# A change to a kernel

A Trainium2 kernel in raw Bass. Each change is traced through the code before it is run; then its result is given, and at the end why.

## The inputs

From the reference program:

~~~python
D_MODEL = 1024
BATCH = 1
SEQ = 1024
DEPTH = 2
DEC_BATCH = 1
DEC_SEQ = 64
PAST_LEN = 1024
CHUNK = 64
D_MIX = D_MODEL
A_WIDTH = D_MIX // 2
A_BLOCKS = 8
A_BLOCK_W = A_WIDTH // A_BLOCKS
CONV_W = 4
LRU_C = 8.0
B_HEAD_DIM = 64
B_WIDTH = D_MIX // 4
B_HEADS = B_WIDTH // B_HEAD_DIM
IDX_HEADS = 8
IDX_DIM = 32
TOPK_MAX = 256
C_HALF = 32
C_HEAD_DIM = 2 * C_HALF
C_WIDTH = D_MIX // 4
C_HEADS = C_WIDTH // C_HEAD_DIM
Q_BLOCK = 128
EPS = 1e-6
IN_SIZES = (A_WIDTH, A_WIDTH, B_WIDTH, B_WIDTH, B_WIDTH, B_WIDTH, IDX_HEADS * IDX_DIM, IDX_DIM, IDX_HEADS,
            C_WIDTH, C_WIDTH, C_WIDTH, C_WIDTH)
D_IN = sum(IN_SIZES)
kernel_name = 'hybrid_rglru_dsa_diffattn_stream_step'
~~~

The reference program's inputs, by name, type and shape:

~~~text
x_prompt: float32 [1, 1024, 1024]
x_sample: float32 [1, 64, 1024]
cache_a_conv: float32 [2, 1, 3, 512]
state_a_h: float32 [2, 1, 512]
cache_b_k: float32 [2, 1, 1024, 4, 64]
cache_b_v: float32 [2, 1, 1024, 4, 64]
cache_b_kidx: float32 [2, 1, 1024, 32]
cache_c_k: float32 [2, 1, 1024, 4, 64]
cache_c_v: float32 [2, 1, 1024, 4, 64]
norm_pre: float32 [2, 1024]
norm_post: float32 [2, 1024]
w_in: float32 [2, 1024, 3368]
w_out: float32 [2, 1024, 1024]
a_conv_w: float32 [2, 4, 512]
a_conv_b: float32 [2, 512]
a_rg_w: float32 [2, 8, 64, 64]
a_rg_b: float32 [2, 512]
a_in_w: float32 [2, 8, 64, 64]
a_in_b: float32 [2, 512]
a_lambda: float32 [2, 512]
c_lam_q1: float32 [2, 32]
c_lam_k1: float32 [2, 32]
c_lam_q2: float32 [2, 32]
c_lam_k2: float32 [2, 32]
c_subln: float32 [2, 64]
~~~

## The kernel

This version passes the check below. Parts that the changes do not touch are left out, as marked.

~~~python
import concourse.bass as bass
from concourse import mybir
from contextlib import ExitStack
DEPTH = 2
P = 128
DM = 1024
KT = DM // P
NPR, NSA = 1024, 64
N = NPR + NSA
NT = 9
SAMPLE = NT - 1
PAST = 1024
AW = 512
AJ = AW // P
# ... lines 15 to 26 left out
UW = 256
# ... lines 28 to 31 left out
RING = 2
# ... lines 33 to 35 left out
def rows(t):
    return P if t < SAMPLE else NSA
def width(t):
    return P * (t + 1) if t < SAMPLE else PAST + NSA
# ... lines 40 to 50 left out
SCORED = [t for t in range(NT) if width(t) > TOPK]
SC0, _at = {}, 0
for _t in SCORED:
    SC0[_t] = _at
    _at += width(_t)
SCW = _at
IXW = SCW // 2 + N
ORDER = [7, SAMPLE, 6, 0, 1, 2, 3, 4, 5]
BITS = 31
SPLITS = [6, 2, BITS - 8]
SHARED = 10
ACT_TILES = [6, 7, SAMPLE]
DVE_TILES = [t for t in SCORED if t not in ACT_TILES]
# ... lines 64 to 76 stand in the diff
ATT = [(t, kind, h) for t in ORDER for kind in "CB" for h in range(units_of(t, kind))]
NTH = [ORDER.index(t) for t, _, _ in ATT]
FIRST = [NTH.index(n) for n in range(NT)] + [len(ATT)]
FIRST_B = [FIRST[n] + 4 for n in range(NT)]
def maps_of(i):
    t, kind, _ = ATT[i]
    return 2 if kind == "C" and t != SAMPLE else 1
def last_map(n, kind):
    i = (FIRST_B[n] if kind == "C" else FIRST[n + 1]) - 1
    return ("qk", i, maps_of(i) - 1)
def proj_steps(t):
    return KT if t == SAMPLE else 2 * KT
# ... lines 89 to 92 left out
def schedule():
    units = ATT
    steps = []
    waiting = []
    finish = []
    hold = [FIRST[ORDER.index(SAMPLE) + 1] + FIRST_PROJ]
    begun = [0]
    def scores(i):
# ... lines 101 to 103 left out
        return [[("qk", i, m)] + ([("qk2", i, m)] if units[i][0] == SAMPLE else []) + [("exp", i, m)]
                for m in range(maps_of(i))]
    def take(i, most):
        new = []
        while waiting and most and i >= hold[0]:
            n, q = waiting.pop(0)
            new.append(("proj", n, q))
            most -= 1
            if q == proj_steps(ORDER[n]) - 1:
                new.append(("square", n))
                late = 2 if mix_place(n + 1) == mix_place(n) else 1
                finish.append((i + 1, n))
                if late == 2:
                    hold[0] = i + 2
        return new
    steps += sum(scores(0), []) + LAST_ROWS
    for i, (t, kind, h) in enumerate(units):
        nk = -(-width(t) // P)
        groups = [("tr", i, g) for g in range(-(-nk // 4))]
        rows_now = [("rows", finish.pop(0)[1])] if finish and finish[0][0] <= i else []
        quota = QUOTA.get(t, 0)
        pv = [("pv", i - 1)] if i else []
        div = [("div", i - 1)] if i else []
        n = NTH[i]
        ytr = []
        if i - FIRST[n] == YTR + 1 and n:
            ytr = [("ytr", n - 1)]
            waiting += [(n - 1, q) for q in range(proj_steps(ORDER[n - 1]))]
        nxt = scores(i + 1)
        one, two = (nxt + [[], []])[:2]
        own = [("comb", i)]
# ... lines 135 to 165 stand in the diff
    steps += new + [("rows", NT - 1)]
    return steps
def front():
    def mm(u, s, p):
        return [("mm", u, s, p, k) for k in range(KT)]
    steps = [("xt", 0), ("xt", 1), ("xt", 2)] + mm("iq", 0, 0) + [("xt", 3)] + mm("iq", 1, 0)
    steps += [("xt", 4), ("xt", 5)] + mm("iq", 0, 1) + [("xt", 6), ("xt", 7), ("xt", 8)] + mm("iq", 1, 1)
    steps += mm("iq", 0, 2) + mm("iq", 1, 2)
    for p in range(2):
        steps += mm("ik", 0, p)
# ... lines 176 to 184 left out
    steps += todo[:KT]
    todo = todo[KT:]
    steps += [("iw",), ("iqs", SCORED[0], 0), ("iqs", SCORED[0], 1)]
    credit = 0.0
    for t in SCORED:
        w = min(width(t), PAST)
        for h in range(HI):
            steps.append(("ix", t, h))
            credit += 0.25 + w / 960 - w / 2400
            if h in (3, 5) and t != SCORED[-1]:
                steps.append(("iqs", SCORED[SCORED.index(t) + 1], h // 4))
            while credit > 0.64 and todo:
                steps.append(todo.pop(0))
                credit -= 0.64
    steps.append(("ixr",))
    todo += [k for u in UNITS[6:10] for s in range(2) for p in range(3) for k in mm(u, s, p)]
    done = 0
    for k in todo:
        steps.append(k)
        if k[4] < KT - 1:
            continue
        done += 1
        steps += after_piece(done)
    for n, (u, g) in enumerate([(u, g) for u in UNITS[10:] for g in range(len(TMG))]):
        if ("tm", u, g) in LAST_ROWS:
            continue
        steps.append(("tm", u, g))
        steps += [("count", b) for b, at in enumerate(COUNTS_AT) if at == n]
    return steps
# ... lines 214 to 218 left out
PAD_C_AT = [FIRST_B[n] if ORDER[n] != SAMPLE else FIRST[n] + 1 for n in range(NT - 1)] + [None]
MAPS = [s for s in STEPS if s[0] == "qk"]
# ... lines 221 to 223 left out
XJOB = {k: n for n, k in enumerate([s for s in FRONT if s[0] in ("xt", "iw", "iqs", "ix", "ixr")])}
# ... lines 225 to 227 left out
TJOB = {k: n for n, k in enumerate([s for s in STEPS if s[0] in ("tr", "ytr")])}
COMBINED = [0 if maps_of(i) == 1 else sum(maps_of(k) == 2 for k in range(i + 1)) for i in range(len(ATT))]
def groups_of(i):
    return -(-(-(-width(ATT[i][0]) // P)) // 4)
def build(nc, x0, w_in, acst, gate_w, npost, w_out, ckT, kidxT, vcache,
# ... lines 233 to 238 left out
    with ctx:
# ... lines 240 to 251 left out
        r_xn, at_xn = region("r_xn", KT * N)
        r_qk, at_qk = region("r_qk", 8 * N)
        r_vg, at_vg = region("r_vg", NT * DM)
        r_ax, at_ax = region("r_ax", AJ * AXW)
        r_ag, at_ag = region("r_ag", AJ * N)
        r_ix, at_ix = region("r_ix", IXW)
        r_sc, at_sc = region("r_sc", SCW + 64)
        r_w, at_w = region("r_w", RING * KT * UW + 320)
# ... lines 260 to 266 left out
        chunk = sb("chunk", P, bf16)
# ... lines 268 to 271 left out
        sm = sb("sm", 256)
        smi = sb("smi", 32, i32)
        xnT = r_xn[:, :].rearrange("p (k n) -> p k n", k=KT)
        kTc = r_xn[:, 0:4 * PAST].rearrange("p (c n) -> p c n", c=4)
        vc = r_xn[:, 4 * PAST:8 * PAST].rearrange("p (k n) -> p k n", k=8)
        wo = r_xn[:, 0:KT * DM].rearrange("p (k n) -> p k n", k=KT)
        qk = r_qk[:, :].rearrange("p (c n) -> p c n", c=8)
# ... lines 279 to 281 left out
        xt = [r_vg[:, t * DM:(t + 1) * DM] for t in range(NT)]
        xsq = r_qk[:, 4 * N:4 * N + DM]
        rl = [r_vg[:, b * N:(b + 1) * N] for b in range(2)]
        ac = [r_vg[:, j * ACW:(j + 1) * ACW] for j in range(AJ)]
        tw = [r_vg[:, (AJ + j) * ACW:(AJ + j + 1) * ACW] for j in range(AJ)]
        tall = r_vg[:, AJ * ACW:2 * AJ * ACW]
        ax = [r_ax[:, j * AXW:(j + 1) * AXW] for j in range(AJ)]
# ... lines 289 to 291 left out
        ag = r_ag[:, :].rearrange("p (j n) -> p j n", j=AJ)
# ... lines 293 to 305 left out
        qb = [rounded("qb_" + b, 4 * P, at)[:, :].rearrange("p (g c n) -> p g c n", g=2, c=2)
              for b, at in (("hi", at_xn + 4 * KT * DM), ("lo", at_w + 4 * 3904))]
# ... lines 308 to 315 left out
        unsel = {t: ixh[:, SC0[t]:SC0[t] + width(t)] for t in SCORED}
        eqs = ixh[:, SCW:SCW + N]
        eqn = r_ix[:, :].bitcast(u16)[:, SCW + N:SCW + 2 * N]
        sc = {t: r_sc[:, SC0[t]:SC0[t] + width(t)] for t in SCORED}
        ex = [r_sc[:, b * N:(b + 1) * N] for b in range(4)]
        ring = [r_w[:, b * KT * UW:(b + 1) * KT * UW].rearrange("p (k n) -> p k n", k=KT) for b in range(RING)]
# ... lines 322 to 326 left out
        wg = r_res[:, :].rearrange("p (j g n) -> p j g n", j=AJ, g=2)
        res = r_res
        res2, gpost2 = (a[:, :].rearrange("p (s b) -> p s b", s=2) for a in (r_res, gpost))
        ssx, rsx = sm[:, 0:NT], sm[:, 16:16 + NT]
        iw = sm[:, 32:32 + NT * HI].rearrange("p (t h) -> p t h", t=NT)
        cnt, need = sm[:, 104:111], sm[:, 112:119]
        sp4, nsp8 = sm[:, 124:128], sm[:, 220:224]
        spt = sm[:, 128:144].rearrange("p (a j) -> p a j", a=4)
        lams = sm[:, 144:148]
        nlam = sm[:, 148:149]
        negm = sm[:, 152:156]
        den = sm[:, 156:160]
        rden = sm[:, 160:164]
        mixc = sm[:, 164:166]
        msc, rsc = sm[:, 168:172], sm[:, 172:176]
        sso, rso, sso2 = sm[:, 176:178], sm[:, 178:180], sm[:, 180:181]
        hl = sm[:, 184:192].rearrange("p (j g) -> p j g", j=AJ)
        cvl = sm[:, 192:216].rearrange("p (j g c) -> p j g c", j=AJ, g=2)
        lamp = sm[:, 216:217]
        v, smask, cb, kb = smi[:, 0:7], smi[:, 7:14], smi[:, 14:21], smi[:, 21:28]
        bits = sb("bits", 32, i32)
        limit, kbf, maskf = sm[:, 224:231], sm[:, 231:238], sm[:, 238:241]
        sti, maski = sm[:, 241:256].bitcast(i32), smi[:, 28:31]
# ... lines 350 to 358 left out
        def sem(name):
            s = ctx.enter_context(nc.semaphore(name))
            SEMS.append(s)
            return s
# ... lines 363 to 371 left out
        x_in = [sem("x_in%d" % t) for t in range(NT)]
        cst_in, wg_zero, wg_in = sem("cst_in"), sem("wg_zero"), sem("wg_in")
        w_ready = [sem("w_ready0"), sem("w_ready1")]
# ... lines 375 to 393 left out
        hl_ready = sem("hl_ready")
        sel_ready = sem("sel_ready")
        cand_ready, act_counted = sem("cand_ready"), sem("act_counted")
        lam_s, lam_e, lam_ready = sem("lam_s"), sem("lam_e"), sem("lam_ready")
        negm_ready, comb_ready = sem("negm_ready"), sem("comb_ready")
        yh_ready, y_ready = sem("yh_ready"), sem("y_ready")
        yT_ready = sem("yT_ready")
        sso_ready, rso_ready, res_ready = sem("sso_ready"), sem("rso_ready"), sem("res_ready")
        xres_in, half_out = sem("xres_in"), sem("half_out")
        cst_next, w_next = sem("cst_next"), sem("w_next")
# ... lines 404 to 410 stand in the diff
        diag_made = ctx.enter_context(nc.semaphore("diag_made"))
# ... lines 412 to 425 stand in the diff
                    ins = nc.vector.memset(sm[:, 224 + b:225 + b], float(2 ** (BITS - 1 - b)))
                ins.then_inc(bits_made, 1)
                dve.wait_ge(bits_made, 1)
                nc.vector.tensor_copy(bits[:, 0:BITS], sm[:, 224:224 + BITS]).then_inc(bits_made, 1)
                dve.wait_ge(setup, 4)
                idr = r_xn[:, 0:P]
                nc.vector.tensor_copy(idr, ident[:, :]).then_inc(setup, 1)
                dve.wait_ge(setup, 5)
                fold = r_xn[:, P:P + DI]
                nc.vector.tensor_tensor(fold, idr[:, 0:DI], idr[:, DI:2 * DI], ALU.add).then_inc(setup, 1)
                dve.wait_ge(setup, 6)
                nc.vector.tensor_tensor(fold, fold, idr[:, 2 * DI:3 * DI], ALU.add).then_inc(setup, 1)
                dve.wait_ge(setup, 7)
                nc.vector.tensor_tensor(fold, fold, idr[:, 3 * DI:4 * DI], ALU.add).then_inc(setup, 1)
                dve.wait_ge(setup, 8)
                for n, m in enumerate((selh, sell)):
                    nc.vector.memset(m[:, :].bitcast(f32), 0.0).then_inc(setup, 1)
                    dve.wait_ge(setup, 9 + 3 * n)
                    for g in (n, n + 2):
                        nc.vector.tensor_copy(m[:, DI * g:DI * (g + 1)], fold).then_inc(setup, 1)
            @block.gpsimd
            def _(pool):
                nc.gpsimd.memset(ident[:, :], 0.0).then_inc(setup, 1)
                nc.gpsimd.memset(diagm[:, :], 0.0).then_inc(setup, 1)
                nc.gpsimd.memset(mhalf[:, :], -0.5)
                nc.gpsimd.memset(chunk[:, :], 0.0).then_inc(setup, 1)
                pool.wait_ge(setup, 3)
                nc.gpsimd.memset(chunk[0:64, 64:128], 1.0)
                nc.gpsimd.affine_select(out=ident[:, :], in_=ident[:, :], compare_op=ALU.not_equal, fill=1.0,
                                        base=0, pattern=[[-1, P]], channel_multiplier=1).then_inc(setup, 1)
                nc.gpsimd.affine_select(out=diagm[:, :], in_=diagm[:, :], compare_op=ALU.not_equal, fill=MASKED,
                                        base=0, pattern=[[-1, P]], channel_multiplier=1).then_inc(diag_made, 1)
                nc.gpsimd.memset(diag2[:, :], 0.0).then_inc(diag_made, 1)
                pool.wait_ge(diag_made, 2)
                for h in range(2):
                    nc.gpsimd.tensor_copy(diag2[0:NSA, NSA * h:NSA * (h + 1)], diagm[0:NSA, 0:NSA])
        def on_slot(key, w=3 * BANK, r=P):
            slot = slot_ap[SLOT[key] % 2][0:r, :]
            if ATT[key[1]][0] != SAMPLE and SLOT[key] % 2:
                slot = slot[:, BANK:] if width(ATT[key[1]][0]) > BANK else ps[0:r, BANK:2 * BANK]
            return slot[:, 0:min(w, slot.shape[1])]
        def wait_filled(eng, key):
            n = SLOT[key]
            eng.wait_ge(filled[n % 2], n // 2 + 1)
# ... lines 470 to 509 left out
        def evac_pT(eng, copy, i, g):
            r, w = P, width(ATT[i][0])
# ... lines 512 to 522 left out
        def combine(dve, link, i, f):
            t, kind, h = ATT[i]
            r, w = P, width(t)
            vec = nc.vector
            for m in range(maps_of(i)):
                wait_drained(dve, ("qk", i, m))
            d = [den[0:r, (f + m) % 4:(f + m) % 4 + 1] for m in range(2)]
            rr = [rden[0:r, 2 * (i % 2) + m:2 * (i % 2) + m + 1] for m in range(2)]
            if kind == "B":
                link(vec.reciprocal(rr[0], d[0]))
                return
            if t == SAMPLE:
                link(vec.reciprocal(rr[0], d[0]))
# ... lines 536 to 547 stand in the diff
            vec = nc.vector
            dve.wait_ge(o_filled, i + 1)
            if n >= 2 and kind == "C" and h == 0:
                dve.wait_ge(t_filled, TJOB[("ytr", n - 2)] + 1)
            if kind == "C" and h == 0 and n >= 1:
                dve.wait_ge(y_ready, 2 * n - 1)
            col = (BW if kind == "C" else 0) + DC * h * (4 // units_of(t, kind))
            yy = yt[n % 2][0:r, col:col + DC]
            rr = rden[:, 2 * (i % 2):2 * (i % 2) + 1]
            if t < SAMPLE:
                vec.tensor_scalar(yy, obank[:, 0:DC], rr, None, ALU.mult).then_inc(o_drained, 1)
            elif kind == "C":
                link(vec.tensor_scalar(ysq[NSA:P, :], obank[NSA:P, 0:DC], rr[NSA:P, :], None, ALU.mult))
                link(vec.tensor_copy(ysq[0:NSA, :], ysq[NSA:P, :]))
                vec.scalar_tensor_tensor(yy, obank[0:NSA, 0:DC], rr[0:NSA, :], ysq[0:NSA, :], ALU.mult,
                                         ALU.add).then_inc(o_drained, 1)
            else:
                link(vec.tensor_scalar(ysq[NSA:P, :], obank[NSA:P, DC:2 * DC], rr[NSA:P, :], None, ALU.mult))
                link(vec.tensor_copy(yt[n % 2][0:NSA, col + DC:col + 2 * DC], ysq[NSA:P, :]))
                vec.tensor_scalar(yy, obank[0:NSA, 0:DC], rr[0:NSA, :], None, ALU.mult).then_inc(o_drained, 1)
# ... lines 568 to 571 left out
        for layer in range(DEPTH):
            x_from = y if layer else x0
            has_prev, has_next = layer > 0, layer + 1 < DEPTH
            base = 1 if has_prev else NT
            ended = None if has_next else ("rows", NT - 1)
            deferred = [("square", NT - 1), ("rows", NT - 1)] if has_next else []
            with nc.Block() as block:
                @block.sync
                def _(sp):
                    def load_next(t):
                        r0 = P * t
                        sp.dma_start(xt[t][0:rows(t), :], y[r0:r0 + rows(t), :]).then_inc(x_in[t], 16)
                    def load_unit(u):
                        if u >= RING:
                            wait_ring_filled(sp, UNIT_END[UNITS[u - RING]])
                        sp.dma_start(ring[u % RING], w_in[layer, u]).then_inc(w_ready[u % RING], 16)
                    if has_prev:
                        load_unit(1)
# ... lines 590 to 595 stand in the diff
                    for half in range(2):
                        hp = slice(64 * half, 64 * half + 64)
                        sp.dma_start(wg[hp, :, :, 64 * half:64 * half + 64], gate_w[layer, half])\
                          .then_inc(wg_in, 16)
                    load_unit(2)
                    sp.wait_ge(ikf_ready, 1)
                    sp.dma_start(o_ik[layer], ikf[0:DI, :]).then_inc(ik_stored, 16)
                    def keys_out(u):
                        for n, (uu, s, p) in enumerate(KPIECES):
                            if uu != u:
# ... lines 606 to 609 left out
                            sp.dma_start(o_k[layer, :, (2 if u == "ck" else 0) + s, c0:c0 + cn], kraw_st[b][:, 0:cn])\
# ... lines 611 to 633 left out
                    for u in range(3, len(UNITS)):
                        load_unit(u)
# ... lines 636 to 642 left out
                    sp.dma_start(kTc, ckT[layer]).then_inc(kc_in, 16)
                    sp.dma_start(vc, vcache[layer]).then_inc(kc_in, 16)
                    sp.wait_ge(cvl_done, AJ)
                    sp.dma_start(o_conv[layer], sm[:, 192:216]).then_inc(stored, 16)
                    sp.wait_ge(hl_ready, 1)
                    sp.dma_start(o_h[layer], sm[:, 184:192]).then_inc(stored, 16)
                    tokens_ready(sp)
                    for n, c in enumerate((0, 2)):
                        sp.dma_start(o_v[layer, n, 0:NPR].rearrange("(t p) n -> p t n", p=P),
                                     vg[:, 0:SAMPLE, c * BW:(c + 1) * BW]).then_inc(stored, 16)
                        sp.dma_start(o_v[layer, n, NPR:N], vg[0:NSA, SAMPLE, c * BW:(c + 1) * BW]).then_inc(stored, 16)
                    last = max(i for i, (t, _, _) in enumerate(ATT) if t == SAMPLE)
                    def finish(n):
                        t = ORDER[n]
                        r, r0 = rows(t), P * t
                        if n >= 1:
                            sp.wait_ge(res_ready, n)
                        sp.dma_start(xres[0:r, :], x_from[r0:r0 + r, :]).then_inc(xres_in, 16)
                    def store(n):
                        t = ORDER[n]
                        r, r0 = rows(t), P * t
                        sp.wait_ge(res_ready, n + 1)
                        sp.dma_start(y[r0:r0 + r, :], res[0:r, :]).then_inc(y_stored, 16)
                    if has_prev:
                        sp.wait_ge(carry_stored, 16)
                    sp.wait_ge(sel_ready, len(SCORED))
                    sp.dma_start(gpost, npost[layer]).then_inc(gpost_in, 16)
                    finish(0)
                    for s in STEPS:
                        if s[0] == "qk" and s[2] == 0:
                            n = NTH[s[1]]
                            if s[1] == PAD_C_AT[n] and n + 1 in STACKED:
# ... lines 675 to 683 stand in the diff
                                sp.wait_ge(res_ready, NT)
                                sp.dma_start(y[r0:r0 + P, 0:BANK], res[:, 0:BANK]).then_inc(y_stored, 16)
                                sp.wait_ge(end_ready, 1)
                                sp.dma_start(y[r0:r0 + P, BANK:DM], res[:, BANK:DM]).then_inc(y_stored, 16)
                                continue
                            store(s[1])
                            if s[1] + 1 < NT:
                                finish(s[1] + 1)
                        elif s == ("pv", len(ATT) - 1) and has_next:
                            sp.wait_ge(o_filled, len(ATT))
# ... lines 694 to 696 left out
                            sp.dma_start(ring[0], w_in[layer + 1, 0]).then_inc(w_next, 16)
                            sp.dma_start(cst[:, :], acst[layer + 1]).then_inc(cst_next, 16)
                            for t in EARLY_X[1]:
                                load_next(t)
                    if has_next:
# ... lines 702 to 704 left out
                    sp.wait_ge(y_stored, 16 * (NT - len(deferred) // 2 + (0 if has_next else 1)))
                    sp.wait_ge(stored, 16 * 6)
                    sp.wait_ge(ik_stored, 16)
                @block.gpsimd
                def _(pool):
                    steps = [0]
                    def link(ins):
                        steps[0] += 1
                        ins.then_inc(pool_step, 1)
                        pool.wait_ge(pool_step, steps[0])
# ... lines 715 to 740 left out
                    for j in range(AJ):
# ... lines 742 to 744 left out
                    for j in range(AJ):
# ... lines 746 to 752 left out
                    pool.wait_ge(gx_done, AJ)
                    pool.wait_ge(root_ready, 1)
                    for j in range(AJ):
                        nc.gpsimd.tensor_tensor(ac[j], ac[j], tw[j], ALU.mult).then_inc(u_ready, 1)
                    for j in range(AJ):
# ... lines 758 to 765 left out
                    pool.wait_ge(ya_ready, AJ)
# ... lines 767 to 792 left out
                    def pad_c(n):
                        t, r = ORDER[n], rows(ORDER[n])
                        cols = slice(P * t, P * t + r)
                        if t == SAMPLE:
                            wait_filled(pool, last_map(n - 1, "C"))
                            for g in range(4):
                                rg = slice(CHALF * g, CHALF * (g + 1))
                                ins = nc.gpsimd.tensor_copy(qsc[rg, g // 2, :, g % 2, :],
                                                            qk[rg, QK0["cq"]:QK0["cq"] + 2, cols])
# ... lines 802 to 810 left out
                        for g in range(4):
                            rg = slice(CHALF * g, CHALF * (g + 1))
                            nc.gpsimd.tensor_copy(qc[0][rg, g // 2, g % 2, :, 0:r],
                                                  qk[rg, QK0["cq"]:QK0["cq"] + 2, cols]).then_inc(qc_hi, 1)
                            pool.wait_ge(qc_hi, 4 * len(before) + g + 1)
                        for g in range(4):
                            rg = slice(CHALF * g, CHALF * (g + 1))
                            nc.gpsimd.tensor_tensor(qc[1][rg, g // 2, g % 2, :, 0:r],
                                                    qk[rg, QK0["cq"]:QK0["cq"] + 2, cols],
# ... lines 820 to 822 left out
                    def pad_b(n):
                        t, r = ORDER[n], rows(ORDER[n])
                        cols = slice(P * t, P * t + r)
                        if t == SAMPLE:
                            wait_filled(pool, last_map(n - 1, "B"))
                            for g in range(2):
                                rg = slice(DB * g, DB * (g + 1))
                                ins = nc.gpsimd.tensor_copy(qsb[rg, :, g, :], qk[rg, QK0["bq"]:QK0["bq"] + 2, cols])
# ... lines 831 to 839 left out
                        for g in range(2):
                            rg = slice(DB * g, DB * (g + 1))
                            nc.gpsimd.tensor_copy(qb[0][rg, g, :, 0:r],
                                                  qk[rg, QK0["bq"]:QK0["bq"] + 2, cols]).then_inc(qb_hi, 1)
                            pool.wait_ge(qb_hi, 2 * len(before) + g + 1)
                        for g in range(2):
                            rg = slice(DB * g, DB * (g + 1))
                            nc.gpsimd.tensor_tensor(qb[1][rg, g, :, 0:r], qk[rg, QK0["bq"]:QK0["bq"] + 2, cols],
# ... lines 848 to 852 left out
                    for s in STEPS:
                        if s[0] == "qk" and s[2] == 0:
# ... lines 855 to 857 left out
                            if s[1] == FIRST[n] and n:
# ... lines 859 to 861 left out
                        if s[0] == "pv":
# ... lines 863 to 882 left out
                            if has_next and s[1] == len(ATT) - 1:
                                for k, tt in enumerate(EARLY_X[0]):
                                    root_x(tt, base + k + 1)
                        elif s[0] == "square":
# ... lines 887 to 890 left out
                            if ORDER[n] == SAMPLE or (n == NT - 1 and not has_next):
# ... lines 892 to 896 left out
                        elif s[0] == "rows":
# ... lines 898 to 909 left out
                            if has_next and n == NT - 2:
                                for k, tt in enumerate(EARLY_X[1] + [NEXT_LATE]):
                                    root_x(tt, base + len(EARLY_X[0]) + k + 1)
                @block.scalar
                def _(act):
                    def square_x(t, n, src):
# ... lines 916 to 918 left out
                        nc.scalar.activation(xsq[0:r, :], src[0:r, :], ACT.Square,
                                             accum_out=ssx[0:r, t:t + 1]).then_inc(ss_ready, 1)
                    if has_prev:
                        b = (NT - 1) % 2
                        nc.scalar.activation(xsq.rearrange("p (s b) -> p s b", s=2), mixbs[mix_place(NT - 1)], ACT.Square,
                                             accum_out=sso[:, b:b + 1]).then_inc(carry_sso, 1)
                    else:
                        for t in range(NT):
                            act.wait_ge(x_in[t], 16)
                            square_x(t, t + 1, xt[t])
# ... lines 929 to 937 left out
                    def evac_fm(u, s, p):
# ... lines 939 to 970 left out
                        elif u in ("ck", "bk"):
# ... lines 972 to 976 left out
                            if u == "bk" and s == p == 0:
                                act.wait_ge(h_ready, 2 * AJ)
# ... lines 979 to 986 left out
                        else:
                            scale = {"cq": CHALF ** -0.5, "bq": DB ** -0.5}.get(u, 1.0)
                            ins = nc.scalar.activation(qk[:, QK0[u] + s, c0:c0 + cn], src, ACT.Copy, scale=scale)
                        drains_ring(ins, key)
                    def weights_out():
                        key = ("iw",)
                        wait_x_filled(act, key)
                        nc.scalar.activation(sm[:, 32:32 + SAMPLE * HI], on_x(key, SAMPLE * HI), ACT.Copy)
                        drains_x(nc.scalar.activation(sm[0:NSA, 32 + SAMPLE * HI:32 + NT * HI],
# ... lines 996 to 1006 left out
                    def relu_out(key, n):
# ... lines 1008 to 1016 left out
                        r, w = rows(t), min(width(t), PAST)
# ... lines 1018 to 1043 left out
                    def rows_out(u, g):
# ... lines 1045 to 1047 left out
                        if u == UNITS[10] and g == 0:
                            act.wait_ge(ya_ready, AJ)
# ... lines 1050 to 1069 left out
                    for s in FRONT:
                        if s[0] == "mm" and s[4] == KT - 1:
                            evac_fm(s[1], s[2], s[3])
                        elif s[0] == "root":
                            act.wait_ge(m2_ready, AJ)
# ... lines 1075 to 1090 left out
                    for s in STEPS:
                        if s in deferred:
                            continue
                        if s[0] == "exp":
                            i, m = s[1], s[2]
                            r, w = P, width(ATT[i][0])
                            c = nmap % 4
                            act.wait_ge(negm_ready, nmap + 1)
                            if i >= 2:
                                last = TJOB[("tr", i - 2, groups_of(i - 2) - 1)]
                                act.wait_ge(t_filled, last + 1)
                            ins = nc.scalar.activation(ex[2 * (i % 2) + m][0:r, 0:w], on_slot(("qk", i, m), w, r), ACT.Exp,
                                                       bias=negm[0:r, c:c + 1], accum_out=den[0:r, c:c + 1])
                            drains(ins, ("qk", i, m))
                            nmap += 1
                        elif s[0] == "tm":
                            rows_out(s[1], s[2])
                        elif s[0] == "tr" and ATT[s[1]][1] == "C":
                            i, g = s[1], s[2]
                            evac_pT(act, nc.scalar.copy, i, g)
                        elif s[0] == "ytr":
                            n = s[1]
                            t = ORDER[n]
                            r = rows(t)
                            act.wait_ge(t_filled, TJOB[s] + 1)
                            src = tbank.rearrange("p (c n) -> p c n", c=4)[:, :, 0:r]
                            dst = yT4[:, t, :, 1, :, 0:r]
                            nc.scalar.activation(dst, src.rearrange("p (a c) n -> p a c n", a=2), ACT.Copy)\
                              .then_inc(t_drained, 1)
                            if has_next and n == NT - 1:
                                for k, tt in enumerate(EARLY_X[1]):
                                    act.wait_ge(x_in[tt], 16 if has_prev else 32)
                                    square_x(tt, base + len(EARLY_X[0]) + k + 1, xt[tt])
                                act.wait_ge(res_ready, NT - 1)
                                square_x(NEXT_LATE, base + NT - 1, res)
                        elif s == ("div", len(ATT) - 1) and has_next:
                            for k, tt in enumerate(EARLY_X[0]):
                                act.wait_ge(x_in[tt], 16 if has_prev else 32)
                                square_x(tt, base + k + 1, xt[tt])
                        elif s[0] == "square":
                            n = s[1]
                            r = rows(ORDER[n])
                            halves = n == NT - 1 and not has_next
# ... lines 1134 to 1140 left out
                            if halves:
                                act.wait_ge(end_filled, 1)
                                nc.scalar.activation(mixsq2[:, 0, :], mixb[:, 0, :], ACT.Square,
                                                     accum_out=sso2[:, :])
                                act.wait_ge(mix_filled, n + 1)
                                nc.scalar.activation(mixsq2[:, 1, :], mixb[:, 1, :], ACT.Square,
                                                     accum_out=sso[:, n % 2:n % 2 + 1]).then_inc(sso_ready, 1)
                                continue
                            if ORDER[n] == SAMPLE:
                                act.wait_ge(y_stored, 16 * n)
                                nc.scalar.activation(res2[0:r, 1, :], mixb[NSA:P, 1, :], ACT.Copy).then_inc(half_out, 1)
                                nc.scalar.activation(mixsq2[0:r, 0, :], mixb[0:r, 0, :], ACT.Square,
                                                     accum_out=sso[0:r, n % 2:n % 2 + 1])
                                act.wait_ge(half_out, 1)
                                nc.scalar.activation(mixsq2[0:r, 1, :], res2[0:r, 1, :], ACT.Square,
                                                     accum_out=sso2[0:r, :]).then_inc(sso_ready, 1)
                                continue
                            nc.scalar.activation(mixsq2[0:r, :, :], mixb[0:r, :, :], ACT.Square,
                                                 accum_out=sso[0:r, n % 2:n % 2 + 1]).then_inc(sso_ready, 1)
                @block.vector
                def _(dve):
                    steps = [0]
                    def link(ins):
                        steps[0] += 1
                        ins.then_inc(dve_step, 1)
                        dve.wait_ge(dve_step, steps[0])
# ... lines 1167 to 1175 left out
                    lam = cst[:, C_LAM:C_LAM + AJ]
                    vec.scalar_tensor_tensor(spt[:, 0, :], lam, -1.0, lam, ALU.mult, ALU.max).then_inc(sp_e, 1)
                    def scale_x(t, n, src):
                        r = rows(t)
                        dve.wait_ge(rs_ready, n)
                        vec.tensor_scalar(xt[t][0:r, :], src[0:r, :], rsx[0:r, t:t + 1], None,
                                          ALU.mult).then_inc(xs_ready, 1)
                    if not has_prev:
                        scale_x(0, 1, xt[0])
                    for t in range(NT):
                        if not has_prev and t + 1 < NT:
                            scale_x(t + 1, t + 2, xt[t + 1])
# ... lines 1188 to 1195 left out
                        key = ("xt", t)
                        wait_x_filled(dve, key)
                        src = on_x(key, DM).rearrange("p (k n) -> p k n", k=KT)[:, :, 0:r]
                        g = cst[:, C_GPRE:C_GPRE + KT].unsqueeze(2).to_broadcast([P, KT, r])
# ... lines 1200 to 1206 left out
                    link(vec.reciprocal(q, q))
# ... lines 1208 to 1225 left out
                    for key in list(RINGJOB)[:2 * len(TOKENS) + 2]:
                        _, u, c, p = key
# ... lines 1228 to 1239 left out
                    for j in range(AJ):
# ... lines 1241 to 1247 left out
                    for t in SCORED:
                        r, w = rows(t), min(width(t), PAST)
# ... lines 1250 to 1274 left out
                    for j in range(AJ):
                        wait_unit(dve, "ax%d" % (j // 2), j % 2)
                        wcol = [cst[:, C_CONVW + AJ * k + j:C_CONVW + AJ * k + j + 1] for k in range(TAPS)]
# ... lines 1278 to 1284 left out
                    for t in SCORED:
                        if t != SAMPLE:
                            vec.memset(sc[t][0:64, width(t) - 64:width(t)], LOWEST)
# ... lines 1288 to 1298 left out
                    for c, t in enumerate(SCORED):
                        vec.memset(limit[:, c:c + 1], float(width(t) - TOPK * (2 if t in ACT_TILES else 1)))
# ... lines 1301 to 1332 left out
                    def settle():
                        va, sa = v[:, ND:NS], smask[:, ND:NS]
                        low, high, one, two, ca = (sti[:, 3 * q:3 * q + 3] for q in range(5))
# ... lines 1336 to 1339 left out
                        link(vec.tensor_tensor(one, low, carry, ALU.bitwise_and))
                        link(vec.tensor_tensor(low, low, m16, ALU.bitwise_and))
                        link(vec.tensor_tensor(high, va, mhi, ALU.bitwise_and))
                        link(vec.tensor_tensor(high, high, one, ALU.add))
                        link(vec.tensor_tensor(two, high, low, ALU.bitwise_or))
                        link(vec.tensor_tensor(cb[:, ND:NS], two, sa, ALU.bitwise_xor))
                        link(count(cb.bitcast(f32), ACT_TILES))
                        link(vec.tensor_scalar(ca, cnt[:, ND:NS], float(TOPK), -1.0, ALU.is_ge, ALU.mult))
                        link(vec.tensor_tensor(two, two, va, ALU.bitwise_xor))
                        link(vec.tensor_tensor(two, two, ca, ALU.bitwise_and))
                        link(vec.tensor_tensor(va, va, two, ALU.bitwise_xor))
# ... lines 1351 to 1354 left out
                    dve.wait_ge(decay_done, AJ)
                    dve.wait_ge(gx_done, AJ)
# ... lines 1357 to 1371 left out
                    dve.wait_ge(h_ready, 2 * AJ)
# ... lines 1373 to 1402 left out
                    for s in STEPS:
# ... lines 1404 to 1424 left out
                        elif s[0] == "rows" and s not in deferred:
# ... lines 1426 to 1429 left out
                            if n == 0:
                                dve.wait_ge(gpost_in, 16)
# ... lines 1432 to 1457 left out
                def _(pe):
# ... lines 1459 to 1490 left out
                    def unit_in(u):
                        n = UNITS.index(u)
                        loaded = n // RING + (0 if has_prev and n % RING == 0 else 1)
                        if loaded:
                            pe.wait_ge(w_ready[n % RING], 16 * loaded)
                        return ring[n % RING]
                    def channels(u, s, p, k):
                        key = ("fm", u, s, p)
                        w = ring[UNITS.index(u) % RING]
                        if u == "ik":
# ... lines 1501 to 1508 left out
                            if k == KT - 1:
# ... lines 1510 to 1512 left out
                        if k == 0:
                            unit_in(u)
                            wait_ring_free(key)
                            if u == "iq":
                                t = min(3 * p + 2, SAMPLE)
                                wait_x_drained(pe, ("xt", t))
                                wait_x_drained(pe, ("xt", t - 1))
                        ins = nc.tensor.matmul(on_ring(key, cn), w[:, k, P * s:P * (s + 1)],
                                               xnT[:, k, c0:c0 + cn], start=(k == 0), stop=(k == KT - 1))
                        if k == KT - 1:
# ... lines 1523 to 1543 left out
                    def index(t, h):
# ... lines 1545 to 1551 left out
                        for c0, b0, cn in even_pieces(min(width(t), PAST)):
# ... lines 1553 to 1572 left out
                    def token_rows(u, g):
# ... lines 1574 to 1577 left out
                        if t0 == SAMPLE:
                            for k in range(KT):
                                for j in range(2):
                                    ins = nc.tensor.matmul(on_ring(key)[NSA * j:NSA * (j + 1), 0:BW // 2],
                                                           xnT[:, k, NPR:N], w[:, k, BW // 2 * j:BW // 2 * (j + 1)],
                                                           start=(k == 0), stop=(k == KT - 1))
                            fills_ring(ins, key)
                            return
                        for t in range(t0, t1):
                            for k in range(KT):
                                ins = nc.tensor.matmul(on_ring(key)[:, BW * (t - t0):BW * (t - t0 + 1)],
                                                       xnT[:, k, P * t:P * (t + 1)], w[:, k, :],
                                                       start=(k == 0), stop=(k == KT - 1))
                        fills_ring(ins, key)
                    for s in FRONT:
                        if s[0] == "xt":
# ... lines 1594 to 1596 left out
                        elif s[0] == "iw":
                            head_weights()
                            pe.wait_ge(setup, 14)
# ... lines 1600 to 1620 left out
                    for s in STEPS:
                        if s[0] in ("qk", "qk2"):
                            i, m = s[1], s[2]
                            t, kind, h = ATT[i]
                            r, w = P, width(t)
                            if t == SAMPLE and not seen_sample:
                                pe.wait_ge(kc_in, 32)
                                seen_sample = True
                            parts = pieces(w)
                            if t == SAMPLE:
                                parts = parts[:1] if s[0] == "qk" else parts[1:]
                            s = ("qk", i, m)
# ... lines 1633 to 1650 left out
                            for c0, cn in parts:
# ... lines 1652 to 1667 left out
                                elif diag:
                                    ins = nc.tensor.matmul(out[:, cn - P:cn], diagm[:, :], chunk[:, :],
# ... lines 1670 to 1674 left out
                        elif s[0] == "tr":
                            i, g = s[1], s[2]
                            r, w = P, width(ATT[i][0])
# ... lines 1678 to 1682 left out
                            elif g == 0:
                                wait_drained(pe, ("qk", i, 0))
# ... lines 1685 to 1689 left out
                        elif s[0] == "pv":
                            i = s[1]
                            t, kind, h = ATT[i]
                            r, w = P, width(t)
# ... lines 1694 to 1708 left out
                        elif s[0] == "ytr":
# ... lines 1710 to 1718 left out
                        elif s[0] == "proj":
                            n, part = s[1], s[2]
# ... lines 1721 to 1723 left out
                            if part == 0:
                                if same_place(n):
                                    pe.wait_ge(mix_drained, same_place(n)[-1] + 1)
                                if mix_place(n) == 2:
                                    wait_drained(pe, MAPS[-1])
                                    wait_drained(pe, MAPS[-2])
                                if not same_place(n):
                                    wide = FIRST[ORDER.index(SAMPLE) + (1 if n == 0 else 2)] - 1
                                    wait_drained(pe, ("qk", wide, 0))
                                    wait_drained(pe, ("qk", wide - 1, 0))
                                pe.wait_ge(t_drained, TJOB[("ytr", n)] + 1)
# ... lines 1735 to 1740 stand in the diff
                                for j in range(2):
                                    ins = nc.tensor.matmul(mixb[NSA * j:NSA * (j + 1), j, :], yk,
                                                           wo[:, k, BANK * j:BANK * (j + 1)],
                                                           start=(k == 0), stop=(k == KT - 1))
                            else:
                                half = part // KT
                                ins = nc.tensor.matmul(mixb[:, half, :], yk, wo[:, k, BANK * half:BANK * (half + 1)],
                                                       start=(k == 0), stop=(k == KT - 1))
                            if part == proj_steps(t) - 1:
                                ins.then_inc(mix_filled, 1)
                            elif n == NT - 1 and part == KT - 1 and not has_next:
# ... lines 1752 to 1755 left out
def kernel(x_prompt, x_sample, cache_a_conv, state_a_h, cache_b_k, cache_b_v, cache_b_kidx, cache_c_k, cache_c_v,
           norm_pre, norm_post, w_in, w_out, a_conv_w, a_conv_b, a_rg_w, a_rg_b, a_in_w, a_in_b, a_lambda,
# ... lines 1758 to 1770 left out
    w = np.asarray(w_in).reshape(L, KT, P, at).transpose(0, 2, 1, 3)
# ... lines 1772 to 1775 left out
    for u in UNITS:
        if u == "ik":
            fill = np.zeros((L, P, KT, UW - P - HI), f)
# ... lines 1779 to 1782 left out
    def channels(a, n):
        return np.asarray(a).reshape(L, n, AJ, P).transpose(0, 3, 1, 2)
    buf = np.asarray(cache_a_conv).reshape(L, 3, AJ, P).transpose(0, 3, 2, 1)
    init = np.array([[0.8 - 0.6 * math.exp(-0.3 * l), 1.0 - (0.8 - 0.6 * math.exp(-0.3 * l))] for l in range(L)], f)
    lamv = np.concatenate([np.asarray(a) for a in (c_lam_q1, c_lam_k1, c_lam_q2, c_lam_k2)], axis=1)
    acst = np.concatenate([
# ... lines 1789 to 1791 left out
        np.asarray(norm_pre).reshape(L, KT, P).transpose(0, 2, 1),
# ... lines 1793 to 1795 left out
    gate_w = gate_w.reshape(L, AJ, 2, 2, 64, 64).transpose(0, 2, 4, 1, 3, 5)
    def heads_first(a):
        return np.asarray(a).reshape(L, PAST, 2, P).transpose(0, 3, 2, 1)
    arrays = {
        "x0": np.concatenate([np.asarray(x_prompt)[0], np.asarray(x_sample)[0]], axis=0),
        "w_in": w_units,
# ... lines 1802 to 1804 left out
        "w_out": np.asarray(w_out).reshape(L, KT, P, DM).transpose(0, 2, 1, 3),
# ... lines 1806 to 1811 left out
    outs = {"y": (N, DM), "o_k": (L, P, 4, N), "o_ik": (L, DI, N), "o_v": (L, 2, N, BW),
            "o_conv": (L, P, AJ * 2 * 3), "o_h": (L, P, AJ * 2)}
# ... lines 1814 to 1819 left out
    o_conv = o_conv.reshape(L, P, AJ, 2, 3).transpose(3, 0, 4, 2, 1).reshape(2, L, 1, 3, AW)
    o_h = o_h.reshape(L, P, AJ, 2).transpose(3, 0, 2, 1).reshape(2, L, 1, AW)
# ... lines 1822 to 1830 left out
~~~

## The check

Each version is built for the chip and then run in the instruction-level simulator with its race detector on. The run must end, and the outputs must be finite and agree with the reference within bounds. A version can fail by a data race, a semaphore race, a deadlock, NaN or inf, wrong values, a read of memory that it has not written, or a refusal by the build. The simulator fills memory that was never written with NaN and refuses most reads of bytes that still belong to an earlier tile.

## Change 1, to the kernel above

~~~diff
--- before.py
+++ after.py
@@ -64,13 +64,14 @@
 ND = len(DVE_TILES)
 NS = len(SCORED)
 COUNTS_AT = [3, 4, 4, 5, 6, 6, 7, 8, 8, 9]
-FIRST_PROJ = 3
+FIRST_PROJ = 1
 QUOTA = {0: 3, 1: 2, 2: 2, 3: 3, 4: 2, 5: 2, 6: 1}
 YTR = 2
 NARROW_MIX = (1, 3)
 LATE, NEXT_LATE = ORDER[-1], ORDER[-2]
 EARLY_X = [[0, 1, 2], [t for t in range(3, NT) if t not in ORDER[-2:]]]
 NARROW_END = 7
+FIRST_X = 3
 LAST_ROWS = [("tm", "cv", 3), ("tm", "cv", 4)]
 def units_of(t, kind):
     return 2 if (t, kind) == (SAMPLE, "B") else 4
@@ -135,31 +136,34 @@
         plain = t == SAMPLE or kind == "B"
         if len(groups) == 1:
             head = one[:-1] + ytr + one[-1:] + own if plain else own + one[:-1] + ytr + one[-1:]
-            steps += head + take(i, 1) + pv + two + take(i, quota - 1) + groups + div + rows_now
+            soon = rows_now if width(t) > 2 * P else []
+            steps += head + take(i, 1) + pv + soon + two + take(i, quota - 1) + groups + div
+            steps += [] if soon else rows_now
         elif t == SAMPLE:
             ahead = []
             if i + 2 < len(units) and maps_of(i + 1) == maps_of(i + 2) == 1:
                 ahead = scores(i + 2)[0]
-            steps += one[:-1] + ytr + one[-1:] + own + rows_now + two[:-1]
+            early = i == FIRST[n]
+            steps += one[:-1] + ytr + ([] if early else one[-1:]) + own + rows_now + two[:-1]
             if ahead and len(ahead) == 3:
-                steps += groups[:1] + ahead[:1] + groups[1:2] + ahead[1:2] + groups[2:] + pv + ahead[2:] + div
+                steps += groups[:1] + (one[-1:] if early else []) + ahead[:1] + groups[1:2] + ahead[1:2] + groups[2:] + pv + ahead[2:] + div
             elif ahead:
                 steps += groups[:1] + ahead[:1] + groups[1:2] + pv + groups[2:] + ahead[1:] + div
             else:
                 steps += groups[:1] + two[-1:] + pv + groups[1:] + div
         elif plain:
-            steps += one[:-1] + ytr + one[-1:] + own + take(i, 1) + groups[:1] + two + rows_now
-            steps += take(i, quota - 1) + pv + div + groups[1:]
+            steps += one[:-1] + ytr + one[-1:] + own + take(i, 1) + groups[:1] + two
+            steps += take(i, quota - 1) + pv + div + groups[1:] + rows_now
         else:
             steps += own + one[:-1] + ytr + two[:-1] + take(i, 1) + groups[:1] + rows_now + one[-1:] + two[-1:]
             steps += take(i, quota - 1) + pv + div + groups[1:]
     last = len(units)
     hold[0] = last
     steps += [("pv", last - 1), ("div", last - 1)]
-    while waiting:
+    while len(waiting) > 2:
         hold[0] = last
-        steps += take(last, 2 * KT)
-    steps += [("ytr", NT - 1)] + [("rows", n) for _, n in finish]
+        steps += take(last, len(waiting) - 2)
+    steps += [("ytr", NT - 1)] + take(last, 2) + [("rows", n) for _, n in finish]
     waiting += [(NT - 1, q) for q in range(proj_steps(ORDER[-1]))]
     hold[0] = last
     new = take(last, 2 * KT)
@@ -404,7 +408,8 @@
         end_filled, end_scaled, end_ready = sem("end_filled"), sem("end_scaled"), sem("end_ready")
         carry_sso, carry_rso, carry_mix = sem("carry_sso"), sem("carry_rso"), sem("carry_mix")
         carry_res, carry_stored = sem("carry_res"), sem("carry_stored")
-        kc_in, wo_in, gpost_in = sem("kc_in"), sem("wo_in"), sem("gpost_in")
+        kc_in, gpost_in = sem("kc_in"), sem("gpost_in")
+        wo_in, wo_in2 = sem("wo_in"), sem("wo_in2")
         stored, y_stored, ik_stored = sem("stored"), sem("y_stored"), sem("ik_stored")
         setup = ctx.enter_context(nc.semaphore("setup"))
         bits_made = ctx.enter_context(nc.semaphore("bits_made"))
@@ -412,14 +417,15 @@
         with nc.Block() as block:
             @block.sync
             def _(sp):
-                for t in range(NT):
-                    r0 = P * t
-                    sp.dma_start(xt[t][0:rows(t), :], x0[r0:r0 + rows(t), :]).then_inc(x_in[t], 16)
+                for t in range(FIRST_X):
+                    sp.dma_start(xt[t][:, :], x0[P * t:P * (t + 1), :]).then_inc(x_in[t], 16)
                     if t == 1:
                         sp.dma_start(cst[:, :], acst[0]).then_inc(cst_in, 16)
-                    if t == 2:
-                        sp.dma_start(ring[0], w_in[0, 0]).then_inc(w_ready[0], 16)
-                sp.dma_start(ring[1], w_in[0, 1]).then_inc(w_ready[1], 16)
+                sp.dma_start(ring[0], w_in[0, 0]).then_inc(w_ready[0], 16)
+            @block.scalar
+            def _(act):
+                act.wait_ge(setup, 3)
+                nc.scalar.activation(sm[64:P, 200:201], chunk[64:P, 0:1], ACT.Square)
             @block.vector
             def _(dve):
                 for b in range(BITS):
@@ -536,12 +542,12 @@
                 r1 = rr[0][NSA:P, :]
                 link(vec.tensor_tensor(r1, r1, nlam[NSA:P, :], ALU.mult))
                 return
-            vec.reciprocal(rr[0], d[0])
             link(vec.reciprocal(rr[1], d[1]))
             cf = mixc[0:r, i % 2:i % 2 + 1]
             link(vec.tensor_scalar(cf, d[0], rr[1], nlam[0:r, :], ALU.mult, ALU.mult))
             e0, e1 = ex[2 * (i % 2)][0:r, 0:w], ex[2 * (i % 2) + 1][0:r, 0:w]
             vec.scalar_tensor_tensor(e0, e1, cf, e0, ALU.mult, ALU.add).then_inc(comb_ready, 1)
+            link(vec.reciprocal(rr[0], d[0]))
         def divide(dve, i, link):
             t, kind, h = ATT[i]
             n, r = NTH[i], rows(t)
@@ -590,6 +596,11 @@
                         r0 = P * LATE
                         sp.wait_ge(carry_res, 1)
                         sp.dma_start(y[r0:r0 + P, :], res[:, :]).then_inc(carry_stored, 16)
+                    else:
+                        for t in range(FIRST_X, NT):
+                            r0 = P * t
+                            sp.dma_start(xt[t][0:rows(t), :], x0[r0:r0 + rows(t), :]).then_inc(x_in[t], 16)
+                        load_unit(1)
                     for g in range(4):
                         sp.dma_start(ikc[DI * g:DI * (g + 1), :], kidxT[layer]).then_inc(ikc_in, 16)
                     sp.wait_ge(wg_zero, 1)
@@ -675,9 +686,12 @@
                                 cross_c(n + 1)
                             if s[1] == FIRST[n] and n in STACKED[1:]:
                                 cross_b(n)
+                        elif s == ("qk2", last, 0):
+                            wait_filled(sp, ("qk", last, 0))
+                            sp.dma_start(wo[:, 0:AJ, :], w_out[layer, :, 0:AJ, :]).then_inc(wo_in, 16)
                         elif s == ("pv", last):
                             sp.wait_ge(o_filled, last + 1)
-                            sp.dma_start(wo, w_out[layer]).then_inc(wo_in, 16)
+                            sp.dma_start(wo[:, AJ:KT, :], w_out[layer, :, AJ:KT, :]).then_inc(wo_in2, 16)
                         elif s[0] == "rows" and s not in deferred:
                             if s == ended:
                                 r0 = P * LATE
@@ -1735,6 +1749,8 @@
                             if n == 0 and part == 0:
                                 pe.wait_ge(wo_in, 16)
                                 pe.wait_ge(ya_ready, AJ)
+                            if n == 0 and part == AJ:
+                                pe.wait_ge(wo_in2, 16)
                             k = part % KT
                             yk = ag[:, k, P * t:P * t + r] if k < AJ else yTb[k - AJ][t][:, 0:r]
                             if t == SAMPLE:
~~~

### Trace

1. The diff, hunk by hunk.
- Constants: `FIRST_PROJ` goes from 3 to 1, which sets the first `hold[0]`. `FIRST_X = 3` is new.
- `schedule()`: `rows` moves in the narrow and plain branches, one `exp` moves in the SAMPLE branch, and the tail keeps two `proj` steps until after `("ytr", NT - 1)`.
- Semaphores: `wo_in2` is added.
- Setup block: SP loads x tiles 0..2, `cst` and `ring[0]`. A ScalarE `Square` reads `chunk[64:P, 0:1]` and writes `sm[64:P, 200:201]`.
- `combine`: the reciprocal into `rr[0]` moves behind the `comb_ready` instruction and becomes linked.
- Layer block, SP: without a previous layer it loads x tiles 3..8 and unit 1.
- SP: `wo` is loaded in two halves, on `wo_in` and `wo_in2`.
- PE: `wo_in2` is awaited at n 0, part 4.

2. Unit numbers. Tile 7 has 8 units (0..7), SAMPLE has 4 C and 2 B (8..13), and each later tile has 8. So `FIRST` = 0, 8, 14, 22, 30, 38, 46, 54, 62, 70, and `last` on SP is 13.

3. Setup activation. Is `chunk` written before it is read? Pool increments `setup` on the memsets of `ident`, `diagm` and `chunk`. The fourth increment follows `pool.wait_ge(setup, 3)`, and DVE increments only after `wait_ge(setup, 4)`. So 3 means exactly those three memsets. Pool's next write is `chunk[0:64, 64:128]`, on other partitions. DVE's setup writes to `sm` start at column 224. Closed.

4. x loads and ring. `xt[3..8]` go to `r_vg` on `x_in[t]`, and ScalarE waits `x_in[t]` at 16 for each tile. `load_unit(1)` has `u < RING`, so it waits for nothing and adds 16 to `w_ready[1]`, the same count as the removed line. With `has_prev`, only the first branch loads it. Closed.

5. `wo` halves. `wo[:, 0:AJ, :]` is `r_xn` columns 0..4095, exactly `kTc` (4*1024). `wo[:, AJ:KT, :]` is 4096..8191, exactly `vc`. Can the first half overwrite keys still being read? SP waits for `filled` of ("qk", 13, 0), SAMPLE's last scores. PE rewrites `s` to that key for both `qk` and `qk2`, and matmuls complete in program order by the Trainium skill's TensorE page, so earlier key reads are finished. The second half keeps `o_filled >= 14`, after the last SAMPLE pv. The fill-increment lines are left out, but the key is the complete slot's.

6. `wo` readers. At n 0, part 0 PE waits `wo_in` 16 and reads k 0. At part 4 it waits `wo_in2` 16 and reads k 4..7. Parts run in order, so the second column half and later n are covered. `hold[0]` is now 14 + 1 = 15. `("pv", 13)` is emitted in trip 14, so SP issues both DMAs without needing a projection. For n 0, `wide` = 13, and the waits for qk 13 and 12 to drain remain. Closed.

7. `combine`. `cf` uses `d[0]` and `rr[1]`; the latter is linked. `rr[0]` has no use in `combine` for this path. `divide` reads it in a later step, after the linked reciprocal. DVE reads `d[0]` later than `comb_ready`. Its den slot is rewritten by the exp four maps on, which needs a later `negm_ready` from the same DVE queue, behind the link's wait. Closed.

8. SAMPLE `early`, trip 8. The order becomes qk 9, qk2 9, comb 8, qk 10's leading pieces as scheduled around tr(8,0), exp 9, tr(8,1). ScalarE evacuates tr(8,0) before exp 9. That transpose needs exp 8 and earlier work, not exp 9. qk 10 reuses exp 8's slot. The `negm` order and `nmap` order are unchanged. No cycle appears in the printed lines.

9. Moved `rows`. In trip 54 + x (tile 5, plain), `rows_now` is at the end. The matching `square` was emitted by `take` at least one trip earlier, since `finish` holds `i + 1`. With two successive projections in one place, `hold` is `i + 2`, past that `rows`. No reversal. The narrow-branch `soon` placement is also a whole trip after the square.

10. The tail. `("ytr", 7)` is emitted when `i - FIRST[8] == 3`, trip 65, and adds 16 proj steps of n 7. Tile 5 has `QUOTA` 2, so each of trips 65..69 takes at most 2, 10 in all. At least 6 steps of n 7 remain. The new loop `while len(waiting) > 2` empties to exactly two: (7, 14) and (7, 15). Then comes
`steps += [("ytr", NT - 1)] + take(last, 2) + [("rows", n) for _, n in finish]`.
`take` emits `("square", 7)` only after q 15. The new order is ytr 8, proj 7/14, proj 7/15, square 7, rows 7. `finish` is read after `take`, so rows 7 is present. Formerly square 7 stood before ytr 8.

11. Does any engine need rows 7 inside ytr 8? In layer 0 `has_next` is true. ScalarE's `ytr` branch, for n = NT - 1 = 8, writes `t_drained`, squares the `EARLY_X[1]` tiles, then executes
`act.wait_ge(res_ready, NT - 1)`
`square_x(NEXT_LATE, base + NT - 1, res)`.
The value is 8. SP's `store(n)` waits `res_ready, n + 1` before storing `res`, so 8 stands for rows 0..7 complete. `NEXT_LATE` is `ORDER[-2]`, tile n = 7, read out of `res`, which confirms that meaning.

12. Can rows 7 complete while ScalarE stands there? The sum of squares for n 7 comes from ScalarE's own `square` branch, which increments `sso_ready`. Tile n 7 is `ORDER[7]` = 4, neither SAMPLE nor the halves case, so it uses the last activation of that branch. `("square", 7)` is now behind ytr 8 in the loop `for s in STEPS`. `deferred` holds only square 8 and rows 8, so square 7 is not taken elsewhere. ScalarE's queue is strict FIFO. The Pool and DVE lines joining `sso_ready` to `rso_ready` and `res_ready` are mostly left out, but rows 7 scales by that statistic, and the only printed producer of it is this square.

13. The cycle: ScalarE waits `res_ready >= 8` inside ytr 8; that needs rows 7 on DVE; rows 7 needs the statistic of square 7; square 7 is later on ScalarE. `res_ready` stops at 7. PE itself can finish proj 7/15, since `t_drained` was incremented earlier, so nothing on PE breaks or causes the cycle. SP also stops in its `res_ready` wait for store 7.

14. Weighing. Steps 3 to 9 found no race in the printed lines. The cycle of steps 10 to 13 holds on every schedule in layer 0, before any final output can be compared. The forecast is a hang at the end of the first layer.

Verdict before the run: it deadlocks (chance of passing: 4 in 100).

### Result

The version deadlocked.

~~~text
DeadlockException: Deadlock detected!
simulate(): machine quiescent with 7 timeline(s) still parked — deadlock:
  Core 0: PL waits for ACT, ACT waits for PL.
  Core 0: PL is stuck at I-1106 (TensorScalarPtr, kernel.py:907): sso_ready (Sem190) is 7 and must be >= 8. ACT I-2249 (Activation, kernel.py:1172) would add 1, but comes 3 instructions after I-2244, where ACT is stuck; 9 more instructions would add to it.
  Core 0: ACT is stuck at I-2244 (EventSemaphore, just before kernel.py:933): res_ready (Sem192) is 7 and must be >= 8. PL I-1111 (TensorTensor, kernel.py:922) would add 1, but comes 3 instructions after I-1106, where PL is stuck; 9 more instructions would add to it.
  Core 0: DVE is stuck at I-4303 (EventSemaphore, just before kernel.py:1464): rso_ready (Sem191) is 7 and must be >= 8. PL I-1108 (TensorTensor, kernel.py:909) would add 1, but comes 1 instruction after I-1106, where PL is stuck; 9 more instructions would add to it.
  Core 0: PE is stuck at I-7492 (EventSemaphore, just after kernel.py:1763): barrier_Pool_Activation_PE_DVE_SP_release (Sem97) is 0 and must be >= 1. PL I-7499 (EventSemaphore) would add 4, but comes 17 instructions after I-1106, where PL is stuck; 3 more instructions would add to it.
  Core 0: SP is stuck at I-476 (DMACopy, kernel.py:676): res_ready (Sem192) is 7 and must be >= 8. PL I-1111 (TensorTensor, kernel.py:922) would add 1, but comes 3 instructions after I-1106, where PL is stuck; 9 more instructions would add to it.
~~~

## Trying a fix

Step 13 names this cycle: ACT parks at `res_ready` 7 of 8 inside ytr 8, PL at `sso_ready` 7 of 8, whose ACT increment lies 3 instructions on. The tail reordering caused it. `square_x(NEXT_LATE, ...)` must follow square 7; moving it keeps the new projection order.

~~~diff
--- before.py
+++ after.py
@@ -1136,6 +1136,7 @@
                                     act.wait_ge(x_in[tt], 16 if has_prev else 32)
                                     square_x(tt, base + len(EARLY_X[0]) + k + 1, xt[tt])
-                                act.wait_ge(res_ready, NT - 1)
-                                square_x(NEXT_LATE, base + NT - 1, res)
+                        elif s == ("rows", NT - 2) and has_next:
+                            act.wait_ge(res_ready, NT - 1)
+                            square_x(NEXT_LATE, base + NT - 1, res)
                         elif s == ("div", len(ATT) - 1) and has_next:
                             for k, tt in enumerate(EARLY_X[0]):
~~~

ScalarE now reaches square 7 before waiting for `res_ready` 8, so Pool and DVE can finish rows 7. The `ss_ready` order stays `EARLY_X[1]`, then `NEXT_LATE`. Only square 7 now follows the `EARLY_X[1]` squares; the `EARLY_X[0]` squares already preceded it. Left-out buffer waits and the second layer, which the hang hid, remain the risk; a pass is likely. Chance of passing: 83 in 100.

The patched version passed the check.

The run confirms that the cycle was the only fault the check met; it does not prove any other hunk alone, and the patched version was not run on a chip. The patch cures the fault and keeps the projection order; `NEXT_LATE`'s square merely leaves ytr 8. Taken literally, "Only square 7 now follows" is false: `NEXT_LATE`'s square also follows, and the change, not the patch, put square 7 there.

## Why change 1 failed

The deciding rule comes from the code and the message: an engine cannot wait on a count whose producer needs a later instruction of its own queue. The Trainium skill states that ScalarE's queue is strict FIFO. Before the change the same wait was protected because square 7 preceded ytr 8. A chip would hang too (not run): the skill lists unsatisfiable semaphore waits as a cause of hangs.

The trace in hindsight. The forecast was right, by the real cause. Steps 10 to 12 decided it.

Step 9 is false in "trip 54 + x (tile 5, plain)": trips 54 to 61 are tile 4, and tile 5 starts at 62. Step 8 misplaces qk 10 in trip 8: the diff gives tr(8,0), exp 9, qk 10, tr(8,1), qk2 10, so exp 9 comes before all of qk 10. Step 13 is incomplete in "that needs rows 7 on DVE": the message names Pool as the engine that adds to `res_ready`, and Pool is itself held on `sso_ready`. DVE is parked on `rso_ready`, which Pool also adds to; whether Pool's add to `res_ready` waits for DVE's rows 7 as well rests on left-out lines.

Step 12 rested on left-out Pool and DVE lines; the message supplies the link through Pool. Step 7's `negm_ready` order also rests on left-out lines. The patched version keeps every hunk of the change, so the simulator raised no fault over the `wo` halves, the moved reciprocal or the early exp in that combination.

To carry over. When a schedule edit moves a step past another, list every wait inside the step that now comes first on each engine, and check that no awaited count depends on the moved step in that same engine's queue.
